# A change to a kernel

A Trainium2 kernel in Tile. Each change is traced through the code before it is run; then its result is given, and at the end why.

## The inputs

From the reference program:

~~~python
D_MODEL = 1024
BATCH = 1
SEQ = 512
DEPTH = 2
ATT_HEADS = 8
ATT_HEAD_DIM = 64
ATT_ROPE_DIM = ATT_HEAD_DIM // 4
ATT_ROPE_THETA = 500000.0
DILATED_GROUPS = ((128, 1), (512, 4), (2048, 16))
RET_HEADS = 8
RET_QK_DIM = 64
RET_V_DIM = 2 * RET_QK_DIM
RET_THETA = 10000.0
RET_CHUNK = 128
D_FF = 4 * D_MODEL
PLE_DIM = 256
NORM_EPS = 1e-6
GN_EPS = 1e-5
MASK_VALUE = -1e30
ATT_W = ATT_HEADS * ATT_HEAD_DIM
RET_QK_W = RET_HEADS * RET_QK_DIM
RET_V_W = RET_HEADS * RET_V_DIM
IN_SPLITS = (ATT_W, ATT_W, ATT_W, RET_QK_W, RET_QK_W, RET_V_W, RET_V_W, D_MODEL, D_MODEL)
IN_WIDTH = sum(IN_SPLITS)
kernel_name = "hybrid_dilated_attn_retention_block"
_drawn_inputs = setup_inputs
def setup_inputs(seed: int = 0) -> dict:
    key = jax.random.key(seed)
    ks = jax.random.split(key, 16)
    def dense(k, shape, fan_in):
        return jax.random.normal(k, shape, jnp.float32) * (fan_in ** -0.5)
    def gain(k):
        return 1.0 + 0.05 * jax.random.normal(k, (DEPTH, D_MODEL), jnp.float32)
    expo = 5.0 + jnp.arange(RET_HEADS, dtype=jnp.float32)
    base_logit = jnp.log(jnp.exp2(expo) - 1.0)
    ret_decay_logit = base_logit[None, None, :] + 0.1 * jax.random.normal(ks[10], (DEPTH, 2, RET_HEADS), jnp.float32)
    return {
        "x": jax.random.normal(ks[0], (BATCH, SEQ, D_MODEL), jnp.float32),
        "p": jax.random.normal(ks[1], (DEPTH, BATCH, SEQ, PLE_DIM), jnp.float32),
        "w_in": dense(ks[2], (DEPTH, D_MODEL, IN_WIDTH), D_MODEL),
        "w_att_out": dense(ks[3], (DEPTH, ATT_W, D_MODEL), ATT_W),
        "w_ret_out": dense(ks[4], (DEPTH, RET_V_W, D_MODEL), RET_V_W),
        "w_out": dense(ks[5], (DEPTH, D_MODEL, D_MODEL), D_MODEL),
        "w_mlp_up": dense(ks[6], (DEPTH, D_MODEL, D_FF), D_MODEL),
        "w_mlp_down": dense(ks[7], (DEPTH, D_FF, D_MODEL), D_FF),
        "w_ple_gate": dense(ks[8], (DEPTH, D_MODEL, D_MODEL), D_MODEL),
        "w_ple_proj": dense(ks[9], (DEPTH, PLE_DIM, D_MODEL), PLE_DIM),
        "ret_decay_logit": ret_decay_logit,
        "norm_mix_pre": gain(ks[11]),
        "norm_mix_post": gain(ks[12]),
        "norm_mlp_pre": gain(ks[13]),
        "norm_mlp_post": gain(ks[14]),
        "norm_ple": gain(ks[15]),
    }
def setup_inputs(seed=0):
    import zlib
    import numpy as np
    out = dict(_drawn_inputs(seed))
    spreads = {}
    factors = {}
    for name, (base, spread) in spreads.items():
        noise = np.random.default_rng([zlib.crc32(name.encode()), seed]).standard_normal(out[name].shape)
        drawn = base * np.exp(spread * noise) if base else spread * noise
        out[name] = __import__('jax').numpy.asarray(drawn.astype(out[name].dtype))
    for name, factor in factors.items():
        out[name] = (out[name] * factor).astype(out[name].dtype)
    return out
~~~

## The kernel

This version passes the check below.

~~~python
from contextlib import ExitStack
import numpy as np
import concourse.bass as bass
import concourse.tile as tile
from concourse import mybir
from concourse._compat import with_exitstack
F32 = mybir.dt.float32
F32R = mybir.dt.float32r
AF = mybir.ActivationFunctionType
ALU = mybir.AluOpType
AX = mybir.AxisListType
PSUM = bass.MemoryType.PSUM
DRAM = bass.MemoryType.DRAM
P = 128
S = 512
D = 1024
NL = 2
NT = S // P
KD = D // P
FF = 4096
NEG = 1.0e30
PLAN_LAYER = (
    [("va", c) for c in range(4)]
    + [("qa", c) for c in range(2)] + [("ka", c) for c in range(2)]
    + [("qa", 2 + c) for c in range(2)] + [("ka", 2 + c) for c in range(2)]
    + [("qr", c) for c in range(2)] + [("kr", c) for c in range(2)]
    + [("vr", c) for c in range(4)]
    + [("g", c) for c in range(4)]
    + [("qr", 2 + c) for c in range(2)] + [("kr", 2 + c) for c in range(2)]
    + [("vr", 4 + c) for c in range(4)]
    + [("g", 4 + c) for c in range(4)]
    + [x for c in range(4) for x in (("ga", 2 * c), ("ga", 2 * c + 1), ("ao", c))]
    + [x for c in range(8) for x in (("gb", c), ("ro", c))]
    + [("wo", c) for c in range(8)]
    + [("pp", c) for c in range(2)]
    + [x for q in range(4) for x in [("up", 8 * q + c) for c in range(8)] + [("dn", 8 * q + c) for c in range(8)]]
    + [("pg", c) for c in range(8)]
)
PLAN = [(i,) + x for i in range(NL) for x in PLAN_LAYER]
CHUNK = {x: n for n, x in enumerate(PLAN)}
def _qk_cols(base, tile_no, ret):
    g, x = divmod(tile_no, 2)
    if ret:
        dims = np.arange(32) + 32 * x
    else:
        dims = np.concatenate([np.arange(8) + 8 * x, np.arange(24) + 16 + 24 * x])
    return np.concatenate([base + (4 * g + h) * 64 + dims for h in range(4)])
def _tcols(w, cols):
    return w[:, cols].reshape(-1, P, P).transpose(1, 0, 2)
def _rows(w, base, c, width=512):
    half, kp = divmod(c, 4)
    b = w[kp * 256:(kp + 1) * 256, base + half * width:base + (half + 1) * width]
    return b.reshape(2, P, width).transpose(1, 0, 2)
def _pack(inp):
    out = np.empty((len(PLAN), P, 1024), np.float32)
    for n, (i, kind, c) in enumerate(PLAN):
        w_in = inp["w_in"][i]
        if kind in ("qa", "ka", "qr", "kr"):
            base = {"qa": 0, "ka": 512, "qr": 1536, "kr": 2048}[kind]
            b = _tcols(w_in, _qk_cols(base, c, kind[1] == "r"))
        elif kind in ("g", "ga", "gb"):
            base = {"g": 3584, "ga": 4608, "gb": 5632}[kind]
            b = _tcols(w_in, np.arange(base + c * P, base + (c + 1) * P))
        elif kind in ("va", "vr"):
            b = _rows(w_in, {"va": 1024, "vr": 2560}[kind], c)
        elif kind == "ao":
            b = np.concatenate([_tcols(inp["w_att_out"][i], np.arange(f * P, (f + 1) * P)) for f in (2 * c, 2 * c + 1)], 1)
        elif kind == "ro":
            b = _tcols(inp["w_ret_out"][i], np.arange(c * P, (c + 1) * P))
        elif kind == "up":
            b = _tcols(inp["w_mlp_up"][i], np.arange(c * P, (c + 1) * P))
        elif kind == "dn":
            q, r = divmod(c, 8)
            b = _rows(inp["w_mlp_down"][i][q * 1024:(q + 1) * 1024], 0, r)
        elif kind == "wo":
            b = _rows(inp["w_out"][i], 0, c)
        elif kind == "pg":
            b = _rows(inp["w_ple_gate"][i], 0, c)
        else:
            w = inp["w_ple_proj"][i]
            b = w[:, c * 512:(c + 1) * 512].reshape(2, P, 512).transpose(1, 0, 2)
        out[n] = b.reshape(P, 1024)
    return out.reshape(-1, 1024)
def _constants():
    tok = np.arange(S, dtype=np.float32)
    def rope(dim, theta):
        inv = np.float32(theta) ** (-np.arange(dim // 2, dtype=np.float32) * np.float32(2.0) / np.float32(dim))
        ang = tok[None, :] * inv.astype(np.float32)[:, None]
        return np.cos(ang).astype(np.float32), np.sin(ang).astype(np.float32)
    cs = np.zeros((2, 4, 32, 2, S), np.float32)
    cs[0, :, :, 0] = 1.0
    c, s = rope(16, 500000.0)
    cs[0, :, :8, 0], cs[0, :, :8, 1] = c, s
    c, s = rope(64, 10000.0)
    cs[1, :, :, 0], cs[1, :, :, 1] = c, s
    n = np.arange(S)
    d = np.abs(n[:, None] - n[None, :])
    count = np.zeros((S, S))
    for window, dil in ((128, 1), (512, 4), (2048, 16)):
        count += ((d % dil == 0) & (d // dil <= window // (2 * dil)))
    lc = np.where(count > 0, 8.0 * np.log(np.maximum(count, 1.0)), -8.0 * NEG).astype(np.float32)
    lc = lc.reshape(NT, P, S).transpose(1, 0, 2)
    rel = (np.arange(896)[None, :] - 384 - np.arange(P)[:, None]).astype(np.float32)
    return {
        "cs": cs.reshape(2, P, 2 * S),
        "lc": np.ascontiguousarray(lc).reshape(P, NT * S),
        "rel": rel,
        "eye": np.eye(P, dtype=np.float32),
    }
@with_exitstack
def block(ctx: ExitStack, tc: tile.TileContext, x, pT, w, dl, gains, cs, lc, rel, eye, out):
    nc = tc.nc
    cst = ctx.enter_context(tc.tile_pool(name="cst", bufs=1))
    wp = ctx.enter_context(tc.tile_pool(name="wp", bufs=5))
    big = ctx.enter_context(tc.tile_pool(name="big", bufs=1))
    tmp = ctx.enter_context(tc.tile_pool(name="tmp", bufs=8))
    sm = ctx.enter_context(tc.tile_pool(name="sm", bufs=8))
    pp = ctx.enter_context(tc.tile_pool(name="pp", bufs=1, space=PSUM))
    dr = ctx.enter_context(tc.tile_pool(name="dr", bufs=1, space=DRAM))
    NAMES = {"A": 8, "V": 8, "P": 6, "kk": 2, "G": 2, "cs": 1, "T": 1}
    def blk(tag, shape, dt=F32, name="blk"):
        return big.tile(shape, dt, name=name, tag=tag, bufs=NAMES[tag])
    def t2(name="t2"):
        return tmp.tile([P, S], F32, name=name, tag="t")
    def bank(tag):
        return pp.tile([P, S], F32, name=tag, tag=tag, bufs={"acc": 4, "s": 2, "tp": 2}[tag])
    def col(n=1, name="c"):
        return sm.tile([P, n], F32, name=name, tag=f"c{n}")
    ident = cst.tile([P, P], F32, name="ident")
    nc.sync.dma_start(ident, eye)
    half = cst.tile([P, NT], F32, name="neghalf")
    nc.vector.memset(half, -0.5)
    uT = cst.tile([P, 2, KD, S], F32R, name="uT")
    raw, wt = {}, {}
    loaded = [0, 0]
    def prefetch(to_raw, to_split):
        while loaded[0] < min(to_raw, len(PLAN)):
            n = loaded[0]
            raw[n] = wp.tile([P, 1024], F32, name="raw", tag="raw", bufs=2)
            nc.sync.dma_start(raw[n], w[n * P:(n + 1) * P, :])
            loaded[0] += 1
        while loaded[1] < min(to_split, len(PLAN)):
            n = loaded[1]
            t = wp.tile([P, 2, 1024], F32R, name="wt", tag="wt", bufs=5)
            r = raw.pop(n)
            nc.scalar.activation(t[:, 0, :], r, AF.Copy)
            nc.vector.tensor_tensor(t[:, 1, :], r, t[:, 0, :].bitcast(F32), op=ALU.subtract)
            wt[n] = t
            loaded[1] += 1
    def chunk(*key):
        n = CHUNK[key]
        prefetch(n + 6, n + 4)
        return wt[n]
    HL = ((0, 0), (0, 1), (1, 0))
    def split(dst, src, scale=None, sub=None):
        sub = sub or nc.vector
        if scale is None:
            nc.scalar.activation(dst[:, 0], src, AF.Copy)
            sub.tensor_tensor(dst[:, 1], src, dst[:, 0].bitcast(F32), op=ALU.subtract)
        else:
            nc.scalar.activation(dst[:, 0], src, AF.Copy, scale=scale)
            nc.vector.scalar_tensor_tensor(dst[:, 1], src, scale, dst[:, 0].bitcast(F32), op0=ALU.mult, op1=ALU.subtract)
    def t_job(key, ps, rhs=None, kts=KD, off=0):
        t = chunk(*key)
        for k in range(kts):
            for n, (a, b) in enumerate(HL):
                r = uT[:, b, k, :] if rhs is None else rhs[k][:, b, :]
                nc.tensor.matmul(ps, lhsT=t[:, a, (off + k) * P:(off + k + 1) * P], rhs=r,
                                 start=k == 0 and n == 0, stop=k == kts - 1 and n == 2)
    def u_lhs(hl, k, t):
        return uT[:, hl, k, t * P:(t + 1) * P]
    def row_mm(ps, ch, j, lhs, k, t, first, last):
        for n, (a, b) in enumerate(HL):
            nc.tensor.matmul(ps, lhsT=lhs(a, k, t), rhs=ch[:, b, j * S:(j + 1) * S],
                             start=first and n == 0, stop=last and n == 2)
    def row_job(keys, lhs, evac, tok_major=False, tick=None):
        n = len(keys)
        if tok_major:
            cs_ = [chunk(*k) for k in keys]
            for t in range(NT):
                ps = bank("acc")
                for k in range(2 * n):
                    row_mm(ps, cs_[k // 2], k % 2, lhs, k, t, k == 0, k == 2 * n - 1)
                    if k == n and pending:
                        flush(0)
                evac(t, ps)
                if tick:
                    tick(n)
        else:
            pss = [bank("acc") for _ in range(NT)]
            for c in range(n):
                ch = chunk(*keys[c])
                for t in range(NT):
                    for j in range(2):
                        row_mm(pss[t], ch, j, lhs, 2 * c + j, t, c == 0 and j == 0, c == n - 1 and j == 1)
                    if c == n - 1:
                        evac(t, pss[t])
                if tick:
                    tick(4)
    def rstd_of(ss, scale, eps, post=None):
        ms = col(name="ms")
        nc.vector.tensor_scalar(ms, ss, scale, eps, op0=ALU.mult, op1=ALU.add)
        r = col(name="rstd")
        nc.gpsimd.tensor_tensor(r, ms, half[:, :1], op=ALU.pow)
        return r
    def gain_row(n):
        g = blk("G", [P, D], name="gain")
        nc.sync.dma_start(g, gains[n:n + 1, :].to_broadcast([P, D]))
        return g
    pending = []
    def flush(keep=0):
        while len(pending) > keep:
            pending.pop(0)()
    def pre_norm(h, t, gain):
        un = blk("P", [P, D], name="un")
        ss = col(name="ss")
        nc.scalar.activation(un, h, AF.Square, accum_out=ss)
        r = rstd_of(ss, 1.0 / D, 1e-6)
        if gain is None:
            nc.vector.tensor_scalar(un, h, r, None, op0=ALU.mult)
        else:
            nc.vector.scalar_tensor_tensor(un, h, r, gain, op0=ALU.mult, op1=ALU.mult)
        def rest():
            for q in range(2):
                ps = bank("tp")
                for k in range(4):
                    nc.tensor.transpose(ps[:, k * P:(k + 1) * P], un[:, (4 * q + k) * P:(4 * q + k + 1) * P], ident)
                p3 = ps.rearrange("p (k n) -> p k n", k=4)
                hi = uT[:, 0, 4 * q:4 * q + 4, t * P:(t + 1) * P]
                nc.scalar.activation(hi, p3, AF.Copy)
                nc.vector.tensor_tensor(uT[:, 1, 4 * q:4 * q + 4, t * P:(t + 1) * P], p3, hi.bitcast(F32), op=ALU.subtract)
        pending.append(rest)
    lg = cst.tile([P, NL * 16], F32, name="lg")
    nlg = cst.tile([P, NL * 16], F32, name="nlg")
    def decays():
        n = NL * 16
        a, e, z, q, acc = (sm.tile([P, n], F32, name=f"dk{i}", tag=f"dk{i}", bufs=1) for i in range(5))
        nc.sync.dma_start(a, dl.to_broadcast([P, n]))
        nc.vector.tensor_scalar(e, a, -1.0, None, op0=ALU.mult)
        nc.vector.tensor_tensor(e, a, e, op=ALU.max)
        nc.scalar.activation(e, e, AF.Exp, scale=-1.0)
        nc.vector.tensor_scalar(q, e, 2.0, None, op0=ALU.add)
        nc.vector.reciprocal(q, q)
        nc.vector.tensor_tensor(z, e, q, op=ALU.mult)
        nc.vector.tensor_tensor(q, z, z, op=ALU.mult)
        nc.vector.memset(acc, 2.0 / 17.0)
        for m in (15, 13, 11, 9, 7, 5, 3, 1):
            nc.vector.tensor_tensor(acc, acc, q, op=ALU.mult)
            nc.vector.tensor_scalar(acc, acc, 2.0 / m, None, op0=ALU.add)
        nc.vector.tensor_tensor(acc, acc, z, op=ALU.mult)
        nc.vector.tensor_scalar(a, a, 0.0, None, op0=ALU.min)
        nc.vector.tensor_tensor(lg, a, acc, op=ALU.subtract)
        nc.vector.tensor_scalar(nlg, lg, -1.0, None, op0=ALU.mult)
    hs = dr.tile([NT, P, D], F32, name="hs")
    def drive(bg, n):
        for _ in range(n):
            if next(bg, None) is None:
                return
    def rope_group(i, mix, g, cst_tile, which):
        cosv, sinv = cst_tile[:, 0, :], cst_tile[:, 1, :]
        kind = which + ("a", "r")[mix]
        x1, x2 = bank("acc"), bank("acc")
        t_job((i, kind, 2 * g), x1)
        yield 1
        t_job((i, kind, 2 * g + 1), x2)
        st = dr.tile([2, P, 2, S], F32, name=f"st{which}", tag=f"st{which}", bufs=4)
        stage[i, mix, g, which] = st
        for o, (u, v, op) in enumerate(((x1, x2, ALU.subtract), (x2, x1, ALU.add))):
            a, b = t2("ra"), t2("rb")
            nc.vector.tensor_tensor(a, u, cosv, op=ALU.mult)
            nc.vector.tensor_tensor(b, v, sinv, op=ALU.mult)
            nc.gpsimd.tensor_tensor(a, a, b, op=op)
            r = blk("P", [P, 2, S], F32R, name="rr")
            split(r, a, sub=nc.gpsimd)
            nc.sync.dma_start(st[o], r.bitcast(F32))
        yield 1
    stage = {}
    def load_qk(i, mix, h):
        g, hh = divmod(h, 4)
        q, k = stage[i, mix, g, "q"], stage[i, mix, g, "k"]
        qs = tmp.tile([P, S], F32R, name="qs", tag="qs", bufs=2)
        kk = blk("kk", [P, 2, S], F32R, name="kk")
        for o in range(2):
            for hl in range(2):
                p0 = hl * 64 + o * 32
                nc.sync.dma_start(qs[p0:p0 + 32, :].bitcast(F32), q[o, hh * 32:(hh + 1) * 32, hl, :])
                nc.sync.dma_start(kk[p0:p0 + 32, :, :].bitcast(F32), k[o, hh * 32:(hh + 1) * 32, :, :])
        return qs, kk
    def att_heads(i, g, va, lct, attT):
        part = None
        for hh in range(4):
            h = 4 * g + hh
            qs, kk = load_qk(i, 0, h)
            zs = []
            for t in range(NT):
                ps = bank("s")
                nc.tensor.matmul(ps, lhsT=qs[:, t * P:(t + 1) * P], rhs=kk[:, 0, :], start=True, stop=False)
                nc.tensor.matmul(ps, lhsT=qs[:, t * P:(t + 1) * P], rhs=kk[:, 1, :], start=False, stop=True)
                z = t2("z")
                nm, den, rd = col(name="nm"), col(name="den"), col(name="rd")
                nc.vector.tensor_tensor_reduce(z, ps, lct[t // 2][:, t % 2, :], -0.125, 3.0e38, ALU.add, ALU.min, nm)
                nc.scalar.activation(z, z, AF.Exp, bias=nm, scale=-1.0, accum_out=den)
                nc.vector.reciprocal(rd, den)
                nc.vector.tensor_scalar(z, z, rd, 0.5, op0=ALU.mult, op1=ALU.mult)
                zs.append(z)
                yield 1
            pt = []
            for k in range(NT):
                ps = bank("tp")
                for t in range(NT):
                    nc.tensor.transpose(ps[:, t * P:(t + 1) * P], zs[t][:, k * P:(k + 1) * P], ident)
                b = blk("P", [P, 2, S], F32R, name="pt")
                split(b, ps)
                pt.append(b)
                yield 1
            o = bank("tp")
            for k in range(NT):
                v = va[k][:, h, :, :].rearrange("p a d -> p (a d)")
                for hl in range(2):
                    nc.tensor.matmul(o, lhsT=v, rhs=pt[k][:, hl, :], start=k == 0 and hl == 0, stop=k == 3 and hl == 1)
            if h % 2 == 0:
                part = t2("part")
            c = t2("cross")
            me, other = slice(64 * (h % 2), 64 * (h % 2) + 64), slice(64 - 64 * (h % 2), 128 - 64 * (h % 2))
            nc.scalar.activation(c[me], o[other], AF.Copy)
            nc.vector.tensor_tensor(part[me], o[me], c[me], op=ALU.add)
            if h % 2:
                b = blk("A", [P, 2, S], F32R, name="attT")
                split(b, part)
                attT.append(b)
            yield 1
    def ret_heads(i, g, vr, relt, gT, retT):
        for hh in range(4):
            h = 4 * g + hh
            qs, kk = load_qk(i, 1, h)
            T = blk("T", [P, 896], name="T")
            T2 = blk("P", [P, 896], name="T2")
            nc.vector.tensor_scalar(T2, relt, nlg[:, i * 16 + 8 + h:i * 16 + 9 + h], None, op0=ALU.mult)
            nc.vector.scalar_tensor_tensor(T, relt, lg[:, i * 16 + h:i * 16 + h + 1], T2, op0=ALU.mult, op1=ALU.min)
            nc.scalar.activation(T, T, AF.Exp)
            rt = []
            for k in range(NT):
                ps = bank("s")
                nc.tensor.matmul(ps, lhsT=kk[:, 0, k * P:(k + 1) * P], rhs=qs, start=True, stop=False)
                nc.tensor.matmul(ps, lhsT=kk[:, 1, k * P:(k + 1) * P], rhs=qs, start=False, stop=True)
                z = t2("rz")
                o = 384 - P * k
                nc.vector.tensor_tensor(z, ps, T[:, o:o + S], op=ALU.mult)
                b = blk("P", [P, 2, S], F32R, name="rt")
                split(b, z, scale=0.125)
                rt.append(b)
                yield 1
            y = t2("y")
            y3 = y.rearrange("p (t e) -> p t e", t=NT)
            for tt in range(2):
                o = bank("tp")
                for t in range(2):
                    for k in range(NT):
                        for hl in range(2):
                            nc.tensor.matmul(o[:, t * 256:(t + 1) * 256],
                                             lhsT=rt[k][:, hl, (2 * tt + t) * P:(2 * tt + t + 1) * P],
                                             rhs=vr[k][:, hh, :, :].rearrange("p a e -> p (a e)"),
                                             start=k == 0 and hl == 0, stop=k == 3 and hl == 1)
                nc.vector.tensor_reduce(y3[:, 2 * tt:2 * tt + 2, :],
                                        o.rearrange("p (t a e) -> p t e a", t=2, a=2), axis=AX.X, op=ALU.add)
                yield 1
            mv = sm.tile([P, NT, 2], F32, name="mv", tag="mv", bufs=3)
            for t in range(NT):
                st = sm.tile([P, 6], F32, name="st", tag="st", bufs=4)
                nc.vector.bn_stats(st, y3[:, t, :])
                nc.vector.bn_aggr(mv[:, t, :], st)
            ve, rs = col(NT, name="ve"), col(NT, name="rs")
            nc.vector.tensor_scalar(ve, mv[:, :, 1], 1e-5, None, op0=ALU.add)
            nc.gpsimd.tensor_tensor(rs, ve, half, op=ALU.pow)
            for t in range(NT):
                nc.vector.tensor_scalar(y3[:, t, :], y3[:, t, :], mv[:, t, 0:1], rs[:, t:t + 1],
                                        op0=ALU.subtract, op1=ALU.mult)
            yield 1
            ps = bank("tp")
            for t in range(NT):
                nc.tensor.transpose(ps[:, t * P:(t + 1) * P], y3[:, t, :], ident)
            z = t2("yz")
            nc.vector.tensor_tensor(z, ps, gT[h], op=ALU.mult)
            b = blk("A", [P, 2, S], F32R, name="retT")
            split(b, z, scale=0.25)
            retT.append(b)
            yield 1
    def one_layer(i, h):
        last = i == NL - 1
        lct = []
        va = [blk("V", [P, 8, 2, 64], F32R, name="va") for _ in range(NT)]
        def evac_va(t, ps):
            p3 = ps.rearrange("p (h d) -> p h d", h=8)
            nc.scalar.activation(va[t][:, :, 0, :], p3, AF.Copy)
            nc.vector.tensor_tensor(va[t][:, :, 1, :], p3, va[t][:, :, 0, :].bitcast(F32), op=ALU.subtract)
        row_job([(i, "va", c) for c in range(4)], u_lhs, evac_va, tok_major=True)
        for c in range(2):
            b = blk("G", [P, 2, S], name="lct")
            nc.sync.dma_start(b, lc[:, c * 1024:(c + 1) * 1024])
            lct.append(b)
        def cs_tile(mix):
            b = blk("cs", [P, 2, S], name="cst")
            nc.sync.dma_start(b, cs[mix])
            return b
        ca = cs_tile(0)
        def pump(gen, bg, n):
            for k in gen:
                drive(bg, n)
        none = iter(())
        attT, retT, gT, fT = [], [], {}, []
        for which in "qk":
            pump(rope_group(i, 0, 0, ca, which), none, 0)
        bg = att_heads(i, 0, va, lct, attT)
        for which in "qk":
            pump(rope_group(i, 0, 1, ca, which), bg, 5)
        cr = cs_tile(1)
        for which in "qk":
            pump(rope_group(i, 1, 0, cr, which), bg, 5)
        drive(bg, 100)
        bg = att_heads(i, 1, va, lct, attT)
        def vr_job(g, bg, n):
            vr = [blk("V", [P, 4, 2, P], F32R, name="vr") for _ in range(NT)]
            def evac(t, ps):
                p3 = ps.rearrange("p (h d) -> p h d", h=4)
                nc.scalar.activation(vr[t][:, :, 0, :], p3, AF.Copy)
                nc.vector.tensor_tensor(vr[t][:, :, 1, :], p3, vr[t][:, :, 0, :].bitcast(F32), op=ALU.subtract)
            row_job([(i, "vr", 4 * g + c) for c in range(4)], u_lhs, evac, tick=lambda m: drive(bg, n))
            return vr
        def g_job(c):
            ps = bank("acc")
            t_job((i, "g", c), ps)
            th = t2("th")
            nc.scalar.activation(th, ps, AF.Tanh, scale=0.5)
            b = tmp.tile([P, S], F32, name="gT", tag="g", bufs=4)
            nc.vector.scalar_tensor_tensor(b, th, 1.0, ps, op0=ALU.add, op1=ALU.mult)
            gT[c] = b
        vr0 = vr_job(0, bg, 5)
        for c in range(4):
            g_job(c)
            drive(bg, 5)
        drive(bg, 100)
        relt = blk("G", [P, 896], name="relt")
        nc.sync.dma_start(relt, rel)
        bg = ret_heads(i, 0, vr0, relt, gT, retT)
        for which in "qk":
            pump(rope_group(i, 1, 1, cr, which), bg, 3)
        vr1 = vr_job(1, bg, 3)
        for c in range(4):
            g_job(4 + c)
            drive(bg, 3)
        drive(bg, 100)
        bg = ret_heads(i, 1, vr1, relt, gT, retT)
        fb = []
        for c in range(4):
            ths = []
            for j in range(2):
                ps = bank("acc")
                t_job((i, "ga", 2 * c + j), ps)
                th = t2("tha")
                nc.scalar.activation(th, ps, AF.Tanh, scale=0.5)
                ths.append(th)
                drive(bg, 3)
            b = blk("V", [P, 2, S], name="fT")
            fb.append(b)
            for j in range(2):
                ps = bank("acc")
                t_job((i, "ao", c), ps, rhs=attT, kts=4, off=4 * j)
                nc.vector.scalar_tensor_tensor(b[:, j, :], ths[j], 1.0, ps, op0=ALU.add, op1=ALU.mult)
            drive(bg, 3)
        drive(bg, 100)
        h = [blk("V", [P, D], name="h") for _ in range(NT)]
        for t in range(NT):
            nc.sync.dma_start(h[t], x[t * P:(t + 1) * P, :] if i == 0 else hs[t])
        ms = []
        for c in range(8):
            ps = bank("acc")
            t_job((i, "gb", c), ps)
            th = t2("thb")
            nc.scalar.activation(th, ps, AF.Tanh, scale=0.5)
            ps = bank("acc")
            t_job((i, "ro", c), ps, rhs=retT)
            m = t2("m")
            nc.vector.scalar_tensor_tensor(m, th, 1.0, ps, op0=ALU.add, op1=ALU.mult)
            nc.gpsimd.tensor_tensor(fb[c // 2][:, c % 2, :], m, fb[c // 2][:, c % 2, :], op=ALU.add)
        for c in range(8):
            src = fb[c // 2][:, c % 2, :]
            split(uT[:, :, c, :], src)
        g_post, g_pre = gain_row(5 * i + 1), gain_row(5 * i + 2)
        acc = [blk("V", [P, D], name="acc") for _ in range(NT)]
        ssq = [[None, None] for _ in range(NT)]
        def evac_wo(hf):
            def f(t, ps):
                hs_ = slice(hf * S, (hf + 1) * S)
                ssq[t][hf] = col(name="ssq")
                j = t2("junk")
                nc.scalar.activation(j, ps, AF.Square, accum_out=ssq[t][hf])
                nc.vector.tensor_tensor(acc[t][:, hs_], ps, g_post[:, hs_], op=ALU.mult)
                if hf:
                    tail(t)
            return f
        def post(t):
            s = col(name="sst")
            nc.vector.tensor_tensor(s, ssq[t][0], ssq[t][1], op=ALU.add)
            r = rstd_of(s, 1.0 / D, 1e-6)
            nc.vector.scalar_tensor_tensor(h[t], acc[t], r, h[t], op0=ALU.mult, op1=ALU.add)
        def tail(t):
            post(t)
            pre_norm(h[t], t, g_pre)
        row_job([(i, "wo", c) for c in range(4)], u_lhs, evac_wo(0))
        row_job([(i, "wo", 4 + c) for c in range(4)], u_lhs, evac_wo(1), tok_major=True)
        praw = blk("A", [P, 2, S], name="praw")
        nc.sync.dma_start(praw, pT[i])
        phl = [blk("A", [P, 2, S], F32R, name="phl") for _ in range(2)]
        for k in range(2):
            split(phl[k], praw[:, k, :])
        g_ple = gain_row(5 * i + 4)
        pn = [blk("P", [P, D], name="pn") for _ in range(NT)]
        psq = [[None, None] for _ in range(NT)]
        for hf in range(2):
            hsl = slice(hf * S, (hf + 1) * S)
            ch = chunk(i, "pp", hf)
            for t in range(NT):
                ps = bank("acc")
                for k in range(2):
                    row_mm(ps, ch, k, lambda a, k, t: phl[k][:, a, t * P:(t + 1) * P], k, t, k == 0, k == 1)
                psq[t][hf] = col(name="psq")
                j = t2("junk")
                nc.scalar.activation(j, ps, AF.Square, accum_out=psq[t][hf])
                nc.vector.tensor_tensor(pn[t][:, hsl], ps, g_ple[:, hsl], op=ALU.mult)
                if hf:
                    s = col(name="pst")
                    nc.vector.tensor_tensor(s, psq[t][0], psq[t][1], op=ALU.add)
                    r = rstd_of(s, 1.0 / D, 1e-6)
                    nc.vector.tensor_scalar(pn[t], pn[t], r, 0.5, op0=ALU.mult, op1=ALU.mult)
        flush()
        g_mpost = gain_row(5 * i + 3)
        acc = [blk("V", [P, D], name="macc") for _ in range(NT)]
        ssq = [[None, None] for _ in range(NT)]
        def evac_dn(q, hf):
            def f(t, ps):
                a = acc[t][:, hf * S:(hf + 1) * S]
                if q == 0:
                    nc.scalar.activation(a, ps, AF.Copy)
                else:
                    nc.vector.tensor_tensor(a, ps, a, op=ALU.add)
                if q == 3:
                    ssq[t][hf] = col(name="ssq")
                    j = t2("junk")
                    nc.scalar.activation(j, a, AF.Square, accum_out=ssq[t][hf])
                    nc.vector.tensor_tensor(a, a, g_mpost[:, hf * S:(hf + 1) * S], op=ALU.mult)
                    if hf:
                        s = col(name="sst")
                        nc.vector.tensor_tensor(s, ssq[t][0], ssq[t][1], op=ALU.add)
                        r = rstd_of(s, 1.0 / D, 1e-6)
                        nc.vector.scalar_tensor_tensor(h[t], acc[t], r, h[t], op0=ALU.mult, op1=ALU.add)
                        pre_norm(h[t], t, None)
            return f
        for q in range(4):
            ff = []
            for c in range(8):
                ps = bank("s")
                t_job((i, "up", 8 * q + c), ps)
                r = t2("relu")
                nc.scalar.activation(r, ps, AF.Relu)
                b = blk("A", [P, 2, S], F32R, name="ff")
                nc.scalar.activation(b[:, 0, :], r, AF.Square)
                nc.vector.tensor_tensor(r, r, r, op=ALU.mult)
                nc.vector.tensor_tensor(b[:, 1, :], r, b[:, 0, :].bitcast(F32), op=ALU.subtract)
                ff.append(b)
            for hf in range(2):
                row_job([(i, "dn", 8 * q + 4 * hf + c) for c in range(4)],
                        lambda a, k, t: ff[k][:, a, t * P:(t + 1) * P], evac_dn(q, hf), tok_major=q == 3 and hf == 1)
        if not last:
            g_next = gain_row(5 * (i + 1))
        def evac_pg(hf):
            def f(t, ps):
                hsl = slice(hf * S, (hf + 1) * S)
                th = t2("thg")
                nc.scalar.activation(th, ps, AF.Tanh, scale=0.5)
                nc.vector.scalar_tensor_tensor(th, th, 1.0, pn[t][:, hsl], op0=ALU.add, op1=ALU.mult)
                nc.vector.tensor_tensor(h[t][:, hsl], h[t][:, hsl], th, op=ALU.add)
                if hf:
                    if last:
                        nc.sync.dma_start(out[t * P:(t + 1) * P, :], h[t])
                    else:
                        nc.sync.dma_start(hs[t], h[t])
                        pre_norm(h[t], t, g_next)
            return f
        for hf in range(2):
            row_job([(i, "pg", 4 * hf + c) for c in range(4)], u_lhs, evac_pg(hf), tok_major=True)
        return h
    g0 = gain_row(0)
    h = [blk("V", [P, D], name="h") for _ in range(NT)]
    for t in range(NT):
        nc.sync.dma_start(h[t], x[t * P:(t + 1) * P, :])
    decays()
    for t in range(NT):
        pre_norm(h[t], t, g0)
        if t == 0:
            flush()
    for i in range(NL):
        h = one_layer(i, h)
def kernel(**inputs):
    import concourse.bacc as _bacc
    from concourse.bass_utils import run_bass_kernel_spmd as _run
    inp = {k: np.asarray(v) for k, v in inputs.items()}
    gains = np.stack([inp[n][i] for i in range(NL)
                      for n in ("norm_mix_pre", "norm_mix_post", "norm_mlp_pre", "norm_mlp_post", "norm_ple")])
    c = _constants()
    data = {
        "x": inp["x"].reshape(S, D),
        "pT": inp["p"].reshape(NL, S, 2, P).transpose(0, 3, 2, 1).reshape(NL, P, 2 * S),
        "w": _pack(inp),
        "dl": inp["ret_decay_logit"].reshape(1, NL * 16),
        "gains": gains,
        "cs": c["cs"], "lc": c["lc"], "rel": c["rel"], "eye": c["eye"],
    }
    nc = _bacc.Bacc("TRN2", target_bir_lowering=False, num_devices=1, dynamic_dma_scratch_size=1024)
    arrays, args = {}, []
    for name, a in data.items():
        a = np.ascontiguousarray(a)
        arrays[f"in_{name}_dram"] = a
        args.append(nc.dram_tensor(f"in_{name}_dram", a.shape, mybir.dt.from_np(a.dtype), kind="ExternalInput").ap())
    args.append(nc.dram_tensor("out_0_dram", (S, D), F32, kind="ExternalOutput").ap())
    with tile.TileContext(nc) as tc:
        block(tc, *args)
    r = _run(nc, [arrays], core_ids=[0])
    return r.results[0]["out_0_dram"].reshape(1, S, D)
~~~

## The check

Each version is built for the chip and then run in the instruction-level simulator with its race detector on. The run must end, and the outputs must be finite and agree with the reference within bounds. A version can fail by a data race, a semaphore race, a deadlock, NaN or inf, wrong values, a read of memory that it has not written, or a refusal by the build. The simulator fills memory that was never written with NaN and refuses most reads of bytes that still belong to an earlier tile. Tile gives a tile its slot at its first write; tiles of one tag take their slots in the order in which the code first writes them, while other ready work may be reordered; a deadlock over slots is found when the kernel is built.

## Change 1, to the kernel above

~~~diff
--- before.py
+++ after.py
@@ -19,6 +19,7 @@
 KD = D // P
 FF = 4096
 NEG = 1.0e30
+RATE = 0.86
 PLAN_LAYER = (
     [("va", c) for c in range(4)]
     + [("qa", c) for c in range(2)] + [("ka", c) for c in range(2)]
@@ -28,8 +29,8 @@
     + [("g", c) for c in range(4)]
     + [("qr", 2 + c) for c in range(2)] + [("kr", 2 + c) for c in range(2)]
     + [("vr", 4 + c) for c in range(4)]
-    + [("g", 4 + c) for c in range(4)]
-    + [x for c in range(4) for x in (("ga", 2 * c), ("ga", 2 * c + 1), ("ao", c))]
+    + [x for c in range(2) for x in (("ga", 2 * c), ("ga", 2 * c + 1), ("ao", c))]
+    + [("g", 4), ("g", 5), ("ga", 4), ("ga", 5), ("ao", 2), ("g", 6), ("g", 7), ("ga", 6), ("ga", 7), ("ao", 3)]
     + [x for c in range(8) for x in (("gb", c), ("ro", c))]
     + [("wo", c) for c in range(8)]
     + [("pp", c) for c in range(2)]
@@ -114,6 +115,7 @@
     wp = ctx.enter_context(tc.tile_pool(name="wp", bufs=5))
     big = ctx.enter_context(tc.tile_pool(name="big", bufs=1))
     tmp = ctx.enter_context(tc.tile_pool(name="tmp", bufs=8))
+    ctx.enter_context(tc.manual_schedule(engines={mybir.EngineType.PE}))
     sm = ctx.enter_context(tc.tile_pool(name="sm", bufs=8))
     pp = ctx.enter_context(tc.tile_pool(name="pp", bufs=1, space=PSUM))
     dr = ctx.enter_context(tc.tile_pool(name="dr", bufs=1, space=DRAM))
@@ -167,25 +169,28 @@
                 r = uT[:, b, k, :] if rhs is None else rhs[k][:, b, :]
                 nc.tensor.matmul(ps, lhsT=t[:, a, (off + k) * P:(off + k + 1) * P], rhs=r,
                                  start=k == 0 and n == 0, stop=k == kts - 1 and n == 2)
+            if k % 2:
+                tick()
     def u_lhs(hl, k, t):
         return uT[:, hl, k, t * P:(t + 1) * P]
     def row_mm(ps, ch, j, lhs, k, t, first, last):
         for n, (a, b) in enumerate(HL):
             nc.tensor.matmul(ps, lhsT=lhs(a, k, t), rhs=ch[:, b, j * S:(j + 1) * S],
                              start=first and n == 0, stop=last and n == 2)
-    def row_job(keys, lhs, evac, tok_major=False, tick=None):
+    def row_job(keys, lhs, evac, tok_major=False):
         n = len(keys)
         if tok_major:
-            cs_ = [chunk(*k) for k in keys]
+            chs = [chunk(*k) for k in keys]
             for t in range(NT):
                 ps = bank("acc")
                 for k in range(2 * n):
-                    row_mm(ps, cs_[k // 2], k % 2, lhs, k, t, k == 0, k == 2 * n - 1)
-                    if k == n and pending:
-                        flush(0)
+                    row_mm(ps, chs[k // 2], k % 2, lhs, k, t, k == 0, k == 2 * n - 1)
+                    if k == n:
+                        flush(2)
+                    if k % 2:
+                        tick()
                 evac(t, ps)
-                if tick:
-                    tick(n)
+                clock[0] += 1
         else:
             pss = [bank("acc") for _ in range(NT)]
             for c in range(n):
@@ -195,8 +200,7 @@
                         row_mm(pss[t], ch, j, lhs, 2 * c + j, t, c == 0 and j == 0, c == n - 1 and j == 1)
                     if c == n - 1:
                         evac(t, pss[t])
-                if tick:
-                    tick(4)
+                    tick()
     def rstd_of(ss, scale, eps, post=None):
         ms = col(name="ms")
         nc.vector.tensor_scalar(ms, ss, scale, eps, op0=ALU.mult, op1=ALU.add)
@@ -208,9 +212,10 @@
         nc.sync.dma_start(g, gains[n:n + 1, :].to_broadcast([P, D]))
         return g
     pending = []
-    def flush(keep=0):
-        while len(pending) > keep:
-            pending.pop(0)()
+    clock = [0]
+    def flush(age=0):
+        while pending and clock[0] - pending[0][0] >= age:
+            pending.pop(0)[1]()
     def pre_norm(h, t, gain):
         un = blk("P", [P, D], name="un")
         ss = col(name="ss")
@@ -229,7 +234,7 @@
                 hi = uT[:, 0, 4 * q:4 * q + 4, t * P:(t + 1) * P]
                 nc.scalar.activation(hi, p3, AF.Copy)
                 nc.vector.tensor_tensor(uT[:, 1, 4 * q:4 * q + 4, t * P:(t + 1) * P], p3, hi.bitcast(F32), op=ALU.subtract)
-        pending.append(rest)
+        pending.append((clock[0], rest))
     lg = cst.tile([P, NL * 16], F32, name="lg")
     nlg = cst.tile([P, NL * 16], F32, name="nlg")
     def decays():
@@ -252,16 +257,25 @@
         nc.vector.tensor_tensor(lg, a, acc, op=ALU.subtract)
         nc.vector.tensor_scalar(nlg, lg, -1.0, None, op0=ALU.mult)
     hs = dr.tile([NT, P, D], F32, name="hs")
-    def drive(bg, n):
-        for _ in range(n):
-            if next(bg, None) is None:
+    side = {"gen": None, "rate": 0.0, "owed": 0.0}
+    def tick():
+        if side["gen"] is None:
+            return
+        side["owed"] += side["rate"]
+        while side["owed"] >= 1.0:
+            side["owed"] -= 1.0
+            if next(side["gen"], None) is None:
+                side["gen"] = None
                 return
+    def drain():
+        while side["gen"] is not None and next(side["gen"], None) is not None:
+            pass
+        side["gen"] = None
     def rope_group(i, mix, g, cst_tile, which):
         cosv, sinv = cst_tile[:, 0, :], cst_tile[:, 1, :]
         kind = which + ("a", "r")[mix]
         x1, x2 = bank("acc"), bank("acc")
         t_job((i, kind, 2 * g), x1)
-        yield 1
         t_job((i, kind, 2 * g + 1), x2)
         st = dr.tile([2, P, 2, S], F32, name=f"st{which}", tag=f"st{which}", bufs=4)
         stage[i, mix, g, which] = st
@@ -273,7 +287,6 @@
             r = blk("P", [P, 2, S], F32R, name="rr")
             split(r, a, sub=nc.gpsimd)
             nc.sync.dma_start(st[o], r.bitcast(F32))
-        yield 1
     stage = {}
     def load_qk(i, mix, h):
         g, hh = divmod(h, 4)
@@ -286,11 +299,28 @@
                 nc.sync.dma_start(qs[p0:p0 + 32, :].bitcast(F32), q[o, hh * 32:(hh + 1) * 32, hl, :])
                 nc.sync.dma_start(kk[p0:p0 + 32, :, :].bitcast(F32), k[o, hh * 32:(hh + 1) * 32, :, :])
         return qs, kk
-    def att_heads(i, g, va, lct, attT):
-        part = None
-        for hh in range(4):
-            h = 4 * g + hh
-            qs, kk = load_qk(i, 0, h)
+    def att_heads(i, va, lct, attT):
+        part = [None]
+        qk = load_qk(i, 0, 0)
+        def pv(h, pt):
+            o = bank("tp")
+            for k in range(NT):
+                v = va[k][:, h, :, :].rearrange("p a d -> p (a d)")
+                for hl in range(2):
+                    nc.tensor.matmul(o, lhsT=v, rhs=pt[k][:, hl, :], start=k == 0 and hl == 0, stop=k == 3 and hl == 1)
+            if h % 2 == 0:
+                part[0] = t2("part")
+            c = t2("cross")
+            me, other = slice(64 * (h % 2), 64 * (h % 2) + 64), slice(64 - 64 * (h % 2), 128 - 64 * (h % 2))
+            nc.scalar.activation(c[me], o[other], AF.Copy)
+            nc.vector.tensor_tensor(part[0][me], o[me], c[me], op=ALU.add)
+            if h % 2:
+                b = blk("A", [P, 2, S], F32R, name="attT")
+                split(b, part[0])
+                attT.append(b)
+        late = None
+        for h in range(8):
+            qs, kk = qk
             zs = []
             for t in range(NT):
                 ps = bank("s")
@@ -303,6 +333,11 @@
                 nc.vector.reciprocal(rd, den)
                 nc.vector.tensor_scalar(z, z, rd, 0.5, op0=ALU.mult, op1=ALU.mult)
                 zs.append(z)
+                if t == 0 and h < 7:
+                    qk = load_qk(i, 0, h + 1)
+                yield 1
+            if late:
+                pv(*late)
                 yield 1
             pt = []
             for k in range(NT):
@@ -313,26 +348,29 @@
                 split(b, ps)
                 pt.append(b)
                 yield 1
-            o = bank("tp")
-            for k in range(NT):
-                v = va[k][:, h, :, :].rearrange("p a d -> p (a d)")
-                for hl in range(2):
-                    nc.tensor.matmul(o, lhsT=v, rhs=pt[k][:, hl, :], start=k == 0 and hl == 0, stop=k == 3 and hl == 1)
-            if h % 2 == 0:
-                part = t2("part")
-            c = t2("cross")
-            me, other = slice(64 * (h % 2), 64 * (h % 2) + 64), slice(64 - 64 * (h % 2), 128 - 64 * (h % 2))
-            nc.scalar.activation(c[me], o[other], AF.Copy)
-            nc.vector.tensor_tensor(part[me], o[me], c[me], op=ALU.add)
-            if h % 2:
-                b = blk("A", [P, 2, S], F32R, name="attT")
-                split(b, part)
-                attT.append(b)
-            yield 1
-    def ret_heads(i, g, vr, relt, gT, retT):
-        for hh in range(4):
-            h = 4 * g + hh
-            qs, kk = load_qk(i, 1, h)
+            late = (h, pt)
+        yield 1
+        pv(*late)
+        yield 1
+    def load_v(i, h):
+        v = blk("V", [P, NT, 2 * P], F32R, name="vh")
+        nc.sync.dma_start(v.bitcast(F32), stage[i, "v", h // 4][:, :, h % 4, :].rearrange("t p e -> p t e"))
+        return v
+    def ret_heads(i, relt, gT, retT):
+        late = None
+        qk, vh = load_qk(i, 1, 0), load_v(i, 0)
+        def finish(h, y3):
+            ps = bank("tp")
+            for t in range(NT):
+                nc.tensor.transpose(ps[:, t * P:(t + 1) * P], y3[:, t, :], ident)
+            z = t2("yz")
+            nc.vector.tensor_tensor(z, ps, gT[h], op=ALU.mult)
+            b = blk("A", [P, 2, S], F32R, name="retT")
+            split(b, z, scale=0.25)
+            retT.append(b)
+        for h in range(8):
+            qs, kk = qk
+            v = vh
             T = blk("T", [P, 896], name="T")
             T2 = blk("P", [P, 896], name="T2")
             nc.vector.tensor_scalar(T2, relt, nlg[:, i * 16 + 8 + h:i * 16 + 9 + h], None, op0=ALU.mult)
@@ -349,6 +387,11 @@
                 b = blk("P", [P, 2, S], F32R, name="rt")
                 split(b, z, scale=0.125)
                 rt.append(b)
+                if k == 0 and h < 7:
+                    qk, vh = load_qk(i, 1, h + 1), load_v(i, h + 1)
+                yield 1
+            if late:
+                finish(*late)
                 yield 1
             y = t2("y")
             y3 = y.rearrange("p (t e) -> p t e", t=NT)
@@ -359,7 +402,7 @@
                         for hl in range(2):
                             nc.tensor.matmul(o[:, t * 256:(t + 1) * 256],
                                              lhsT=rt[k][:, hl, (2 * tt + t) * P:(2 * tt + t + 1) * P],
-                                             rhs=vr[k][:, hh, :, :].rearrange("p a e -> p (a e)"),
+                                             rhs=v[:, k, :],
                                              start=k == 0 and hl == 0, stop=k == 3 and hl == 1)
                 nc.vector.tensor_reduce(y3[:, 2 * tt:2 * tt + 2, :],
                                         o.rearrange("p (t a e) -> p t e a", t=2, a=2), axis=AX.X, op=ALU.add)
@@ -375,16 +418,11 @@
             for t in range(NT):
                 nc.vector.tensor_scalar(y3[:, t, :], y3[:, t, :], mv[:, t, 0:1], rs[:, t:t + 1],
                                         op0=ALU.subtract, op1=ALU.mult)
-            yield 1
-            ps = bank("tp")
-            for t in range(NT):
-                nc.tensor.transpose(ps[:, t * P:(t + 1) * P], y3[:, t, :], ident)
-            z = t2("yz")
-            nc.vector.tensor_tensor(z, ps, gT[h], op=ALU.mult)
-            b = blk("A", [P, 2, S], F32R, name="retT")
-            split(b, z, scale=0.25)
-            retT.append(b)
-            yield 1
+            late = (h, y3)
+        yield 1
+        yield 1
+        finish(*late)
+        yield 1
     def one_layer(i, h):
         last = i == NL - 1
         lct = []
@@ -394,6 +432,7 @@
             nc.scalar.activation(va[t][:, :, 0, :], p3, AF.Copy)
             nc.vector.tensor_tensor(va[t][:, :, 1, :], p3, va[t][:, :, 0, :].bitcast(F32), op=ALU.subtract)
         row_job([(i, "va", c) for c in range(4)], u_lhs, evac_va, tok_major=True)
+        flush()
         for c in range(2):
             b = blk("G", [P, 2, S], name="lct")
             nc.sync.dma_start(b, lc[:, c * 1024:(c + 1) * 1024])
@@ -403,29 +442,17 @@
             nc.sync.dma_start(b, cs[mix])
             return b
         ca = cs_tile(0)
-        def pump(gen, bg, n):
-            for k in gen:
-                drive(bg, n)
-        none = iter(())
-        attT, retT, gT, fT = [], [], {}, []
-        for which in "qk":
-            pump(rope_group(i, 0, 0, ca, which), none, 0)
-        bg = att_heads(i, 0, va, lct, attT)
-        for which in "qk":
-            pump(rope_group(i, 0, 1, ca, which), bg, 5)
-        cr = cs_tile(1)
-        for which in "qk":
-            pump(rope_group(i, 1, 0, cr, which), bg, 5)
-        drive(bg, 100)
-        bg = att_heads(i, 1, va, lct, attT)
-        def vr_job(g, bg, n):
-            vr = [blk("V", [P, 4, 2, P], F32R, name="vr") for _ in range(NT)]
+        attT, retT, gT, fb = [], [], {}, []
+        def vr_job(g):
+            st = dr.tile([NT, P, 4, 2 * P], F32, name="stv", tag="stv", bufs=3)
+            stage[i, "v", g] = st
             def evac(t, ps):
+                b = blk("P", [P, 4, 2, P], F32R, name="vr")
                 p3 = ps.rearrange("p (h d) -> p h d", h=4)
-                nc.scalar.activation(vr[t][:, :, 0, :], p3, AF.Copy)
-                nc.vector.tensor_tensor(vr[t][:, :, 1, :], p3, vr[t][:, :, 0, :].bitcast(F32), op=ALU.subtract)
-            row_job([(i, "vr", 4 * g + c) for c in range(4)], u_lhs, evac, tick=lambda m: drive(bg, n))
-            return vr
+                nc.scalar.activation(b[:, :, 0, :], p3, AF.Copy)
+                nc.vector.tensor_tensor(b[:, :, 1, :], p3, b[:, :, 0, :].bitcast(F32), op=ALU.subtract)
+                nc.sync.dma_start(st[t], b.rearrange("p h a d -> p h (a d)").bitcast(F32))
+            row_job([(i, "vr", 4 * g + c) for c in range(4)], u_lhs, evac)
         def g_job(c):
             ps = bank("acc")
             t_job((i, "g", c), ps)
@@ -434,24 +461,7 @@
             b = tmp.tile([P, S], F32, name="gT", tag="g", bufs=4)
             nc.vector.scalar_tensor_tensor(b, th, 1.0, ps, op0=ALU.add, op1=ALU.mult)
             gT[c] = b
-        vr0 = vr_job(0, bg, 5)
-        for c in range(4):
-            g_job(c)
-            drive(bg, 5)
-        drive(bg, 100)
-        relt = blk("G", [P, 896], name="relt")
-        nc.sync.dma_start(relt, rel)
-        bg = ret_heads(i, 0, vr0, relt, gT, retT)
-        for which in "qk":
-            pump(rope_group(i, 1, 1, cr, which), bg, 3)
-        vr1 = vr_job(1, bg, 3)
-        for c in range(4):
-            g_job(4 + c)
-            drive(bg, 3)
-        drive(bg, 100)
-        bg = ret_heads(i, 1, vr1, relt, gT, retT)
-        fb = []
-        for c in range(4):
+        def a_job(c):
             ths = []
             for j in range(2):
                 ps = bank("acc")
@@ -459,15 +469,40 @@
                 th = t2("tha")
                 nc.scalar.activation(th, ps, AF.Tanh, scale=0.5)
                 ths.append(th)
-                drive(bg, 3)
             b = blk("V", [P, 2, S], name="fT")
             fb.append(b)
             for j in range(2):
                 ps = bank("acc")
                 t_job((i, "ao", c), ps, rhs=attT, kts=4, off=4 * j)
                 nc.vector.scalar_tensor_tensor(b[:, j, :], ths[j], 1.0, ps, op0=ALU.add, op1=ALU.mult)
-            drive(bg, 3)
-        drive(bg, 100)
+        def sides():
+            yield from att_heads(i, va, lct, attT)
+            relt = blk("G", [P, 896], name="relt")
+            nc.sync.dma_start(relt, rel)
+            yield from ret_heads(i, relt, gT, retT)
+        rope_group(i, 0, 0, ca, "q")
+        rope_group(i, 0, 0, ca, "k")
+        rope_group(i, 0, 1, ca, "q")
+        side["gen"], side["rate"], side["owed"] = sides(), RATE, 0.0
+        rope_group(i, 0, 1, ca, "k")
+        cr = cs_tile(1)
+        rope_group(i, 1, 0, cr, "q")
+        rope_group(i, 1, 0, cr, "k")
+        vr_job(0)
+        for c in range(4):
+            g_job(c)
+        rope_group(i, 1, 1, cr, "q")
+        rope_group(i, 1, 1, cr, "k")
+        vr_job(1)
+        a_job(0)
+        a_job(1)
+        g_job(4)
+        g_job(5)
+        a_job(2)
+        g_job(6)
+        g_job(7)
+        a_job(3)
+        drain()
         h = [blk("V", [P, D], name="h") for _ in range(NT)]
         for t in range(NT):
             nc.sync.dma_start(h[t], x[t * P:(t + 1) * P, :] if i == 0 else hs[t])
@@ -521,6 +556,8 @@
             ch = chunk(i, "pp", hf)
             for t in range(NT):
                 ps = bank("acc")
+                if hf == 0 and t == 2 or hf == 1 and t == 3:
+                    flush(2 - 2 * hf)
                 for k in range(2):
                     row_mm(ps, ch, k, lambda a, k, t: phl[k][:, a, t * P:(t + 1) * P], k, t, k == 0, k == 1)
                 psq[t][hf] = col(name="psq")
@@ -532,7 +569,6 @@
                     nc.vector.tensor_tensor(s, psq[t][0], psq[t][1], op=ALU.add)
                     r = rstd_of(s, 1.0 / D, 1e-6)
                     nc.vector.tensor_scalar(pn[t], pn[t], r, 0.5, op0=ALU.mult, op1=ALU.mult)
-        flush()
         g_mpost = gain_row(5 * i + 3)
         acc = [blk("V", [P, D], name="macc") for _ in range(NT)]
         ssq = [[None, None] for _ in range(NT)]
~~~

### Trace

1. The diff, hunk by hunk.
- `RATE = 0.86`, and `PLAN_LAYER` interleaves g4..g7 with ga/ao.
- `tc.manual_schedule(engines={mybir.EngineType.PE})` is entered.
- `t_job` calls `tick()` on odd k. `row_job` loses its `tick` argument, calls the global `tick()`, replaces `flush(0)` with `flush(2)`, and advances `clock[0]` once per token tile.
- `flush` now goes by age, and `pending` holds (clock, rest) pairs.
- `drive` and `pump` become `side`, `tick` and `drain`. `rope_group` is no longer a generator.
- `att_heads` and `ret_heads` cover 8 heads, with qk prefetch and a late pv/finish.
- `one_layer` is reordered and gains a `flush()` after va. The pp loop flushes at two points, and the old `flush()` after it is removed.

2. PLAN order against call order. After vr4..7 the calls are a_job(0), a_job(1), g4, g5, a_job(2), g6, g7, a_job(3). The plan holds ga0, ga1, ao0, ga2, ga3, ao1, g4, g5, ga4, ga5, ao2, g6, g7, ga6, ga7, ao3. They match, and the side generator calls no `chunk`, so the 5-slot "wt" ring still advances in order.

3. Do the side steps reach `attT` and `gT` in time? An 8-k `t_job` gives 4 ticks, an ao job gives 2, and a row_job gives 16. Ticks after the generator starts: rope k 8, then 16, 24, vr 40, g0..3 56, ropes 72, vr 88. 88 × 0.86 = 75.7, so 75 steps. `att_heads` yields 8 + 7·9 + 2 = 73 times, with pv(7) run in step 73. All four `attT` entries therefore exist before a_job(0) indexes `rhs[k]`.

4. `gT` has 4 slots. finish(h) is at retention step 11 + 7h for h ≤ 6. g4 begins at tick 112 (96 steps, retention step 23), after finish(0) at 11 and finish(1) at 18. g6 begins at tick 132 (retention step 40), after finish(2) at 25 and finish(3) at 32. finish(4) at 39 follows g4, finish(5) at 46 follows g5, and finish(6) at 53 follows g6. finish(7) falls in `drain()`. No key is missing and no slot cycle is found here.

5. Tag "A" has 8 slots: four attT and retT0..3 fill it, and retT4 waits for the ao matmuls of a_job(3). Can PE, in program order, block before them? finish(4), finish(5) and finish(6) leave `yz` in tag "t". With tha0, tha1 and y7 that is 6 live of 8, and the "tp" bank is freed by the multiply `nc.vector.tensor_tensor(z, ps, gT[h], op=ALU.mult)`. The ao matmuls read only attT and wt, so they proceed and release the slots.

6. "V" holds va 4 plus two `vh`; later it holds four fT and at most three `vh`, which is within 8. "P" holds four pt or rt tiles with two spare for rr, vr or T2. "kk" and "qs" hold the current and next head. The "stv" view `t p e -> p t e` gives [128, 4, 256], equal to `vh`, and `v[:, k, :]` is the same [128, 256] as the old rhs. The writes `st[t]` precede `load_v` in the code, at vr_job(0) and vr_job(1).

7. Now the age rule. `flush` runs an entry only under `while pending and clock[0] - pending[0][0] >= age:`. Does every `rest()` still come before the first read of its uT columns? In the steady case, dn q=3 hf=1 appends t=0..3 at clocks c..c+3. rest(0) and rest(1) go at dn t=2 and t=3. rest(2) goes at pg t=0 (clock c+4) and rest(3) at pg t=1 (clock c+5). Each is ahead of its reader, pg t=2 and t=3. The pp flushes likewise take rest(2) with 4−2 ≥ 2 (relative clocks), then rest(3), before `up`.

8. The start of the kernel is a different case. The closing lines are unchanged: `pre_norm(h[t], t, g0)` for t = 0..3, with `if t == 0: flush()`. Nothing has advanced the clock, so rest(1), rest(2) and rest(3) all sit in `pending` with stamp 0, while rest(0) has written `uT[..., 0:128]`.

9. The first job is va with `tok_major=True`, n = 4.
- t=0: clock 0. k = 0..7 read `uT[:, hl, k, 0:128]`, which is written. At k == 4, `flush(2)` tests 0 − 0 ≥ 2, which is false. Clock becomes 1.
- t=1: k = 0..4 read `uT[:, hl, k, 128:256]`. Then `flush(2)` tests 1 − 0 ≥ 2, false, and k = 5..7 read the same columns. Clock becomes 2.
- t=2: k = 0..4 read columns 256..383. Then 2 − 0 ≥ 2 holds, and rest(1), rest(2) and rest(3) are all issued.
- t=3: its columns are written by now.
The old line was `if k == n and pending: flush(0)`, which emptied the list in the middle of t=0.

10. Could something else write those columns first? `uT` is one `cst` tile. Its writers are the `hi` activation and the subtract inside `rest`, and the `split(uT[:, :, c, :], src)` late in the layer. Neither precedes va t=1 in the code. Nor can scheduling move them up: the later write to the same bytes is a write after a read and is kept behind the matmul, and PE is held in program order besides. The added `flush()` after va comes too late, and the list is empty by then.

11. So in layer 0 the matmuls for token tile 1, and the first five k of tile 2, take a stationary operand no instruction has written. This memory holds NaN in the simulator. The accesses are ordered, so this is not a race. The write-after-read edge points forward, so it is not a cycle.

12. Weighing: the slot and step counts of 3 to 6 close. Steps 8 and 9 show a fault certain on every schedule, in the first job of the kernel. The forecast is a read of never-written `uT` columns 128..255 at va t=1. Its visible sign may be NaN, so E is the nearest alternative label. How the builder treats `manual_schedule` is not printed and carries no weight.

Verdict before the run: it reads memory that it has not written, or goes out of bounds (chance of passing: 3 in 100).

### Result

The version read memory that it had not written, or went out of bounds.

~~~text
RuntimeError: Attempt to read data for sbuf tensor uT_81 (id: 8) accessed memory that's uninitialized
~~~

## Trying a fix

Steps 8 and 9 found this fault. The message's `uT_81` is the `uT` tile: stamp 0 on rest(1), rest(2) and rest(3) makes `flush(2)` wait until va t=2. The prologue must age its entries per token tile, as the other jobs do; the threshold then stays.

~~~diff
--- before.py
+++ after.py
@@ -633,4 +633,5 @@
     for t in range(NT):
         pre_norm(h[t], t, g0)
+        clock[0] += 1
         if t == 0:
             flush()
~~~

The prologue stamps become 0, 1, 2, 3 and the clock enters va at 4. At va t=0, `flush(2)` issues rest(1) and rest(2); at t=1 it issues rest(3), ahead of every reader. Later jobs compare only differences, so the shift changes nothing there. No tile is added, and four `un` tiles fit the six "P" slots. The remaining risk is a fault later in the reordered layer that this early stop hid. Chance of passing: 88 in 100.

The patched version passed the check.

The pass confirms that stamps 0 to 3 and a clock of 4 at va put each deferred write ahead of its readers; it proves nothing of a chip, where the patched version was not run. The patch cures the fault by moving the writes of tiles 1 to 3 earlier. It gives up no part of the change. Dropping `if t == 0:` would also mend it, with all four writes issued before va and their deferral lost.

## Why change 1 failed

The deciding rule is the check's refusal of unwritten reads, applied to the code's age arithmetic. Before the change, `if k == n and pending: flush(0)` protected these columns: it emptied the whole list in the middle of t=0, whatever the age of its entries.

A chip would be harmed (not run): the code feeds stale bytes into `va[1]` and `va[2]`.

The trace in hindsight. The forecast was right. Steps 8 and 9 decided it, and both hold. Recounting gives the same 88 ticks, 75 steps, 73 attention yields and finish(h) at retention step 11 + 7h for h ≤ 6. No step rested on left-out lines. The result settles the visible sign left open in step 12: the read of `uT` was refused, with no NaN reported. The patched version's pass leaves the slot and step counts of steps 3 to 6 standing in the simulator. The runs showed no second fault.

To carry over. When a deferred write changes from "flush everything" to "flush by age", run the first job by hand with the stamps given before the clock starts, and check that each deferred write still comes before its first reader.
